# Hybrid layer step: retention plus top-k sparse attention over paged caches

A Trainium2 kernel in Tile, and a series of changes to it. Each change is traced through the code, then its result is given.

The kernel normalises nine token tiles, transposes them on TensorE into `XR`, and applies a conditioning shift and scale per 128-row block to give the split operands `HH` and `HL`. Weight columns are streamed through small rotating pools, split into high and low parts, and multiplied three terms at a time into PSUM. Indexer scores drive a bitwise threshold search on VectorE that yields the bias rows `BI` and `BIS`; retention and projections run beside it, and attention over the new and the paged keys follows. Scratch tensors in DRAM carry rows between stages. Dependencies between engines are generated from tile accesses, and the slots of each tag are handed out in the order of first writes.

## The inputs

The reference program's inputs, by name, type and shape:

~~~text
x_prompt: float32 [1, 1024, 1024]
x_sample: float32 [8, 4, 1024]
cache_k: float32 [1, 80, 128, 8, 64]
cache_v: float32 [1, 80, 128, 8, 64]
cache_kidx: float32 [1, 80, 128, 64]
state_ret: float32 [1, 8, 8, 64, 64]
page_table: int32 [8, 8]
c_prompt: float32 [1, 1024]
c_sample: float32 [8, 1024]
w_ada: float32 [1, 1024, 3072]
b_ada: float32 [1, 3072]
g_norm: float32 [1, 1024]
w_in: float32 [1, 1024, 6468]
g_ret: float32 [1, 512]
w_pa: float32 [1, 512, 1024]
w_pr: float32 [1, 512, 1024]
w_out: float32 [1, 1024, 1024]
g_final: float32 [1024]
~~~

## The kernel

This version passes the check below. Parts that the changes do not touch are left out, as marked.

~~~python
import math
from contextlib import ExitStack
import numpy as np
import concourse.bass as bass
import concourse.tile as tile
from concourse import mybir
F32 = mybir.dt.float32
F32R = mybir.dt.float32r
BF = mybir.dt.bfloat16
I32 = mybir.dt.int32
AF = mybir.ActivationFunctionType
OP = mybir.AluOpType
AX = mybir.AxisListType
DRAM = bass.MemoryType.DRAM
PSUM = bass.MemoryType.PSUM
D = 1024
T = 1024
NB, NI = 8, 4
NS = NB * NI
TT = T + NS
CH = TT // 3
KT = D // 128
NH = 8
PAST = 1024
LK = PAST + NS
TOPK = 256
EPS = 1e-6
BIGNEG = -3.0e38
MASKNEG = -1.0e30
O_QA, O_KA, O_VA, O_ZA, O_QI, O_KI, O_QR, O_KR, O_VR, O_ZR, O_GA, O_GR = (
    0, 512, 1024, 1536, 2048, 2304, 2372, 2884, 3396, 3908, 4420, 5444)
C_ID, C_CAUS, C_MSK, C_SEL, C_END = 0, 128, 256, 512, 544
C_MN = C_END
C_BSEL = C_MN + 32
C_MH = C_BSEL + 160
C_SB8 = C_MH + 8
C_HM = C_SB8 + 16
C_ALL = C_HM + 32
R_COS, R_SIN, R_QD, R_KD, R_QDS, R_KDS, R_MB, R_ALL = 0, TT, 2 * TT, 2 * TT + 8, 2 * TT + 16, 2 * TT + 24, 2 * TT + 32, 2 * TT + 40
M_D, M_S, M_ALL = 0, 256, 320
def shape_constants():
# ... lines 42 to 64 left out
    r[:, R_COS:R_COS + TT] = np.tile(np.cos(ang), (4, 1))
    r[:, R_SIN:R_SIN + TT] = np.tile(np.concatenate([-np.sin(ang), np.sin(ang)]), (2, 1))
# ... lines 67 to 80 left out
def extra_inputs():
    c, r, m = shape_constants()
    e = np.zeros((128, 260), np.float32)
    for i in range(128):
        if i % 32 < 16:
            for g in (0, 1):
                e[16 * g + 4 * (i // 32) + i % 4, 128 * g + i] = 1
            e[i, 256 + (i % 32) // 4] = 1
    gio = np.repeat((np.arange(128) % 16).astype(np.int32)[:, None], 8, 1)
    return {"cst": c, "rcs": r, "rdm": m, "sxc": e, "gio": np.ascontiguousarray(gio)}
def gammas(n):
    lg = np.log1p(-np.exp2(-5.0 - np.arange(8, dtype=np.float32))).astype(np.float32)
    return [float(np.exp(x * np.float32(n))) for x in lg]
def hybrid_step(tc, A, outs, dbg=None):
    ctx = ExitStack()
    with ctx:
        _hybrid_step(ctx, tc, A, outs, dbg or {})
def _hybrid_step(ctx, tc, A, outs, dbg):
    nc = tc.nc
    f32 = lambda ap: ap.bitcast(F32)
    cst = ctx.enter_context(tc.tile_pool(name="cst", bufs=1, reuse_waits="tile"))
    dram = ctx.enter_context(tc.tile_pool(name="scr", bufs=1, space=DRAM))
    wp_ = ExitStack()
    wp = wp_.enter_context(tc.tile_pool(name="wp", bufs=2, side="right", reuse_waits="tile"))
    selp = ctx.enter_context(tc.tile_pool(name="selp", bufs=1, reuse_waits="tile"))
    hs_ = ExitStack()
    hp = hs_.enter_context(tc.tile_pool(name="hp", bufs=1, reuse_waits="tile", side="right"))
    ps1 = ExitStack()
    ps = ps1.enter_context(tc.tile_pool(name="ps", bufs=1, reuse_waits="tile", space=PSUM))
    psj_ = ExitStack()
    psj = psj_.enter_context(tc.tile_pool(name="psj", bufs=1, reuse_waits="tile", space=PSUM, side="right"))
    def pj():
        return psj.tile([128, 512], F32, name="pj", bufs=2)
    def pl():
        return ps.tile([128, 1024], F32, name="pl", bufs=2)
    def pt():
        return ps.tile([128, 512], F32, name="pt", bufs=2)
    C = cst.tile([128, C_ALL], F32, name="C")
    nc.sync.dma_start(C, A["cst"])
    ident = C[:, C_ID:C_ID + 128]
    def rsqrt(pool, v, w, n=128):
        y = pool.tile([128, w], F32, name="rs_y", bufs=2)
        t = pool.tile([128, w], F32, name="rs_t", bufs=2)
        y_, t_, v = y[:n], t[:n], v[:n]
        nc.vector.tensor_scalar(t_.bitcast(I32), v.bitcast(I32), 1, None, op0=OP.logical_shift_right)
        nc.vector.tensor_scalar(y_.bitcast(I32), t_.bitcast(I32), -1.0, float(0x5f3759df), op0=OP.mult, op1=OP.add)
        m = None
        if w == 1:
            m = pool.tile([128, 1], F32, name="rs_m", bufs=2)[:n]
            nc.vector.tensor_scalar(m, v, -0.5, None, op0=OP.mult)
        for _ in range(3):
            if w == 1:
                nc.vector.scalar_tensor_tensor(t_, y_, m, y_, op0=OP.mult, op1=OP.mult)
                nc.vector.scalar_tensor_tensor(y_, t_, 1.5, y_, op0=OP.add, op1=OP.mult)
            else:
                nc.vector.scalar_tensor_tensor(t_, y_, -0.5, y_, op0=OP.mult, op1=OP.mult)
                nc.vector.tensor_tensor(t_, t_, v, op=OP.mult)
                nc.vector.scalar_tensor_tensor(y_, t_, 1.5, y_, op0=OP.add, op1=OP.mult)
        return y
    HH = [hp.tile([128, TT], F32R, name=f"hh{k}") for k in range(KT)]
    HL = [hp.tile([128, TT], F32R, name=f"hl{k}") for k in range(KT)]
    gT = cst.tile([128, 4], F32, name="gT")
    def wcols(src, k, f0, n):
        return src[:128 * k, f0:f0 + n].rearrange("(k p) f -> p k f", p=128)
    def wload(pool, src, f0, n, k=KT):
        ws = pool.tile([128, k, 128], F32, name="ws", bufs=2)
        nc.sync.dma_start(ws[:, :, :n], wcols(src, k, f0, n))
        return ws
    def wsplit(pool, ws, n, k=KT):
        wh = pool.tile([128, k, 128], F32R, name="wh", bufs=2)
        wl = pool.tile([128, k, 128], F32R, name="wl", bufs=2)
        nc.scalar.copy(wh[:, :, :n], ws[:, :, :n])
        (nc.vector if len(order) % 3 else nc.gpsimd).tensor_sub(wl[:, :, :n], ws[:, :, :n], f32(wh[:, :, :n]))
        return wh, wl
    def ada_rows(x, w):
        for k in range(KT):
            q = k % 4
            nc.tensor.matmul(x[32 * q:32 * q + 32], scT[:, k], w[:, k], start=(k < 4), stop=(k >= 4))
    w_in = A["w_in"][0]
    def terms(p, w, k, sl):
        wh, wl = w
        nc.tensor.matmul(p, wh[:, k], HH[k][:, sl], start=(k == 0), stop=False)
        nc.tensor.matmul(p, wh[:, k], HL[k][:, sl], start=False, stop=False)
        nc.tensor.matmul(p, wl[:, k], HH[k][:, sl], start=False, stop=(k == KT - 1))
    chunks = [slice(c * CH, c * CH + CH) for c in range(3)]
    def start_two(pool, f0, f1):
        banks = [pj()[:, :CH] for _ in (0, 1)] + [x[:, o:o + CH] for x in (pl(), pl()) for o in (0, 512)]
        W = []
        for f in (f0, f1):
            ws = wload(wp, w_in, f, 128)
            wh, wl = [pool.tile([128, KT, 128], F32R, name="x", bufs=9) for _ in "hl"]
            nc.scalar.copy(wh, ws)
            nc.gpsimd.tensor_sub(wl, ws, f32(wh))
            W.append((wh, wl))
        for k in range(KT):
            for i, p in enumerate(banks):
                terms(p, W[i // 3], k, chunks[i % 3])
        return banks
    scT = cst.tile([128, KT, 32], F32, name="scT")
    xp, xs = A["x_prompt"][0], A["x_sample"].rearrange("b i d -> (b i) d")
    with ExitStack() as s0:
        sp = s0.enter_context(tc.tile_pool(name="sp", bufs=1, reuse_waits="tile"))
        NWA = 5
        craw, th = [sp.tile([128, D], F32, name="wa", bufs=NWA)[:9] for _ in (0, 1)]
        nc.scalar.dma_start(craw[0:1], A["c_prompt"])
        nc.scalar.dma_start(craw[1:9], A["c_sample"])
        rows = sp.tile([48, 128], F32, name="rows")
# ... lines 188 to 191 left out
        cols = sp.tile([128, 48], F32, name="cols")
        ssq = sp.tile([128, 9], F32, name="ssq")
        nc.vector.memset(ssq, 1.0)
        XR = sp.tile([128, KT, TT], F32, name="xr")
        AA = sp.tile([128, KT, 9], F32, name="AA")
        BB = sp.tile([128, KT, 9], F32, name="BB")
        X = {}
        def x_load(t):
            n = 128 if t < 8 else NS
            X[t] = sp.tile([128, D], F32, name="x", bufs=9)
            nc.sync.dma_start(X[t][:n], xp[t * 128:t * 128 + 128] if t < 8 else xs)
        def cond():
            nc.scalar.activation(th, craw, AF.Tanh, scale=0.5)
            nc.vector.scalar_tensor_tensor(th, th, 1.0, craw, op0=OP.add, op1=OP.mult)
            pc = pt()
            for k in range(KT):
                nc.tensor.transpose(pc[:, k * 16:k * 16 + 9], th[:, k * 128:k * 128 + 128], ident[:9, :9])
            nc.vector.memset(scT, 0.0)
            nc.scalar.activation(scT[:, :, :9], pc[:, :KT * 16].rearrange("p (k c) -> p k c", c=16)[:, :, :9],
                                 AF.Copy, scale=0.5)
            pr = pt()
            nc.tensor.transpose(pr[:, :48], rows, ident[:48, :48])
            nc.vector.tensor_copy(cols, pr[:, :48])
            nc.vector.tensor_scalar(cols[:, 8:16], cols[:, 8:16], 1.0, None, op0=OP.add)
            nc.vector.tensor_copy(gT, cols[:, 32:36])
        def x_blocks(t0, t1):
            size = lambda t: 128 if t < 8 else NS
            for t in range(t0, t1):
                n, x = size(t), X[t]
                sq = sp.tile([128, D], BF, name="sq", bufs=2)
                nc.scalar.activation(sq[:n], x[:n], AF.Square, accum_out=ssq[:n, t:t + 1])
            v = sp.tile([128, 3], F32, name="vv", bufs=2)
            nc.vector.tensor_scalar(v, ssq[:, t0:t1], 1.0 / D, EPS, op0=OP.mult, op1=OP.add)
            r = rsqrt(sp, v, 3)
            for t in range(t0, t1):
                n, x = size(t), X[t]
                rt = r[:n, t - t0:t - t0 + 1]
                (nc.vector if t % 2 else nc.gpsimd).tensor_scalar(x[:n], x[:n], rt, 1.0, op0=OP.mult, op1=OP.mult)
                for g in (0, 1):
                    p = pl()[:, :512].rearrange("p (k t) -> p k t", k=4)
                    for k in range(4):
                        c = (4 * g + k) * 128
                        nc.tensor.transpose(p[:, k, :n], x[:n, c:c + 128], ident[:n, :n])
                    (nc.vector.tensor_copy if g else nc.scalar.copy)(XR[:, 4 * g:4 * g + 4, t * 128:t * 128 + n], p[:, :, :n])
        def h_tile(k, w2):
            pm = pt()
            for o, w in enumerate(w2):
                ada_rows(pm[:, 128 * o:128 * o + 128], w)
            ar = sp.tile([128, 256], F32, name="ar", bufs=2)
            nc.scalar.copy(ar, pm[:, :256])
            pm = pt()
            for o in (0, 1):
                nc.tensor.matmul(pm[:, 16 * o:16 * o + 16], ar[:, 128 * o:128 * o + 128], C[:, C_SEL:C_SEL + 16], start=True, stop=True)
            nc.vector.tensor_scalar(AA[:, k], pm[:, 16:25], cols[:, 8 + k:9 + k], cols[:, 24 + k:25 + k], op0=OP.add, op1=OP.mult)
            nc.vector.tensor_scalar(BB[:, k], pm[:, 0:9], cols[:, k:k + 1], None, op0=OP.add)
            h = XR[:, k, :T]
            nc.vector.tensor_scalar(h, h, AA[:, k, 0:1], BB[:, k, 0:1], op0=OP.mult, op1=OP.add)
            hs = XR[:, k, T:].rearrange("p (b i) -> p b i", b=NB)
            for op, ab in ((OP.mult, AA), (OP.add, BB)):
                nc.vector.tensor_tensor(hs, hs, ab[:, k, 1:9].unsqueeze(2).to_broadcast([128, NB, NI]), op=op)
            nc.scalar.copy(HH[k], XR[:, k])
            (nc.vector if k % 2 else nc.gpsimd).tensor_tensor(HL[k], XR[:, k], f32(HH[k]), op=OP.subtract)
        wa = {}
        def load_wa(j):
            wa[j] = sp.tile([128, KT, 128], F32, name="wa", bufs=NWA)
            nc.sync.dma_start(wa[j], wcols(A["w_ada"][0], KT, (j % 2) * 1024 + (j // 2) * 128, 128))
        for t in range(9):
            x_load(t)
        for j in range(NWA - 2):
            load_wa(j)
        x_blocks(0, 3)
        cond()
        for j in range(NWA - 2, NWA):
            load_wa(j)
        x_blocks(3, 6)
        x_blocks(6, 9)
        for k in range(KT):
            h_tile(k, (wa.pop(2 * k), wa.pop(2 * k + 1)))
            for j in (2 * k + NWA, 2 * k + NWA + 1):
                if j < 16:
                    load_wa(j)
        first = start_two(sp, O_KI, O_QI)
    order = [O_QI + 128] + [O_GA + 128 * j for j in range(4)]
    for p in range(4):
# ... lines 276 to 280 left out
    def prefetch():
        if order:
            f0 = order.pop(0)
            split.append((f0, wsplit(wp, wload(wp, w_in, f0, 128), 128)))
    def project(f0, use):
        if not split:
            prefetch()
        g0, w = split.pop(0)
        assert g0 == f0
        prefetch()
        for c, sl in enumerate(chunks):
            p = pj()[:, :CH]
            for k in range(KT):
                terms(p, w, k, sl)
            use(c, p)
    back = []
    def drain():
        while back:
            for _ in back.pop(0):
                pass
    YR = dram.tile([512, TT], F32, name="YR")
    QD, KD = [[dram.tile([512, T], F32, name=n + a) for a in "hl"] for n in ("qd", "kd")]
    ZD = dram.tile([512, TT], F32, name="ZD")
    VD = dram.tile([TT, 512], F32, name="VD")
    GD = dram.tile([9, D], F32, name="GD")
    BSD = dram.tile([NS, LK], BF, name="BSD")
    qs = cst.tile([128, 4, NS], F32, name="qs")
    def split_rows(pool, f0, p, dst, new, x=None):
        hl = [pool.tile([128, TT], F32R, name="raw", bufs=2) for _ in "hl"]
        def use(c, y):
            sl = slice(c * CH, c * CH + CH)
            nc.scalar.copy(hl[0][:, sl], y)
            nc.vector.tensor_sub(hl[1][:, sl], y, f32(hl[0][:, sl]))
            if x is not None:
                nc.scalar.copy(x[:, sl], y)
            if c == 2:
                nc.scalar.copy(new[:, p], y[:, CH - NS:])
        project(f0, use)
        for d, t in zip(dst, hl):
            nc.sync.dma_start(d[128 * p:128 * p + 128], f32(t[:, :T]))
    TG = dram.tile([2 * D, TT], F32, name="TG")
    def retention(gp):
        with ExitStack() as s3:
            rp = s3.enter_context(tc.tile_pool(name="rp", bufs=1, reuse_waits="tile"))
            RC = rp.tile([128, R_ALL], F32, name="rc")
            nc.sync.dma_start(RC, A["rcs"])
            O = rp.tile([128, 9, 2, 64], F32, name="O")
            nc.gpsimd.memset(O[:, 8], 0.0)
            SB = rp.tile([128, 8, 128], F32, name="SB")
            nc.gpsimd.memset(SB, 0.0)
            for p in range(4):
                pair(rp, RC, O, SB, p)
                split_rows(gp, O_QA + 128 * p, p, QD, qs)
                gates(gp, (4 + 2 * p, 5 + 2 * p))
    def big(rp, name):
        return rp.tile([128, 9, 128], F32, name=name, bufs=2 if name == "tmp" else 1)
    def to_tokens(src, use):
        for g in range(3):
            p = pt().rearrange("p (t c) -> p t c", c=128)
            m = 4 if g < 2 else 1
            for t in range(4 * g, 4 * g + m):
                n = 128 if t < 8 else NS
                nc.tensor.transpose(p[:n, t - 4 * g], src[:, t * 128:t * 128 + n], ident)
            use(4 * g, m, 128 if g < 2 else NS, p)
    def pair(rp, RC, O, SB, p):
        g1, g4 = gammas(128), gammas(4)
        flat = lambda t: t.rearrange("p t c -> p (t c)")[:, :TT]
        DM = rp.tile([128, M_ALL], F32, name="dm")
        nc.sync.dma_start(DM, A["rdm"][p])
        ST0 = rp.tile([128, NB, 64], F32, name="st0")
        nc.sync.dma_start(ST0, A["state_ret"][0][:, 2 * p:2 * p + 2].rearrange("b h d e -> (h d) b e"))
        def raw(f0, name):
            x = flat(big(rp, name))
            def use(c, ps_):
                nc.scalar.copy(x[:, c * CH:c * CH + CH], ps_)
            project(f0, use)
            return x
        def rotated(f0, name):
            x = raw(f0, name)
            y = flat(big(rp, "tmp"))
            for o in range(0, 128, 64):
                nc.sync.dma_start(y[o:o + 32], x[o + 32:o + 64])
                nc.sync.dma_start(y[o + 32:o + 64], x[o:o + 32])
            nc.gpsimd.tensor_tensor(x, x, RC[:, R_COS:R_COS + TT], op=OP.mult)
            nc.gpsimd.tensor_tensor(y, y, RC[:, R_SIN:R_SIN + TT], op=OP.mult)
            nc.gpsimd.tensor_tensor(x, x, y, op=OP.add)
            return x
        kT = rotated(O_KR + 128 * p, "krT")
        qT = rotated(O_QR + 128 * p, "qrT")
        vtok = rp.tile([128, 9, 128], F32, name="vtok")
        kd = rp.tile([128, 9, 128], F32, name="kd")
        def use_v(t0, m, n, ps_):
            nc.scalar.copy(vtok[:n, t0:t0 + m], ps_[:n, :m])
        def use_k(t0, m, n, ps_):
            c0 = (R_KD if t0 < 8 else R_KDS) + 2 * p
            nc.vector.tensor_tensor(kd[:n, t0:t0 + m].rearrange("p t (h d) -> p t h d", h=2),
                                    ps_[:n, :m].rearrange("p t (h d) -> p t h d", h=2),
                                    RC[:n, c0:c0 + 2].unsqueeze(1).unsqueeze(3).to_broadcast([n, m, 2, 64]), op=OP.mult)
        to_tokens(raw(O_VR + 128 * p, "tmp"), use_v)
        to_tokens(kT, use_k)
        zsT = rp.tile([128, TT], F32, name="zsT")
        def use_z(c, ps_):
            t = rp.tile([128, CH], F32, name="zt", bufs=2)
            nc.scalar.activation(t, ps_, AF.Tanh, scale=0.5)
            nc.vector.scalar_tensor_tensor(zsT[:, c * CH:c * CH + CH], t, 1.0, ps_, op0=OP.add, op1=OP.mult)
        project(O_ZR + 128 * p, use_z)
        fin = rp.tile([128, 64], F32, name="fin")
# ... lines 388 to 402 left out
        for g in (0, 1):
# ... lines 404 to 410 left out
            sT = rp.tile([128, 2, 4, 128], F32, name="sT", bufs=1)
# ... lines 412 to 427 left out
        qm = rp.tile([128, NB, NS], F32, name="qm")
# ... lines 429 to 434 left out
        ss = rp.tile([NS, 64], F32, name="ss")
# ... lines 436 to 449 left out
        for i in (0, 1):
            r = slice(64 * i, 64 * i + 64)
            vm = rp.tile([NS, NB, 64], F32, name="vm", bufs=1)
# ... lines 453 to 459 left out
        mu = rp.tile([128, 18], F32, name="mu", bufs=1)
# ... lines 461 to 466 left out
        va = rp.tile([128, 18], F32, name="va", bufs=1)
# ... lines 468 to 484 left out
    def gates(gp, js):
        for j in js:
            t = gp.tile([128, TT], F32, name="raw", bufs=2)
            project(O_GA + 128 * j, lambda c, x: nc.scalar.activation(t[:, c * CH:c * CH + CH], x, AF.Tanh, scale=0.5))
            nc.sync.dma_start(TG[128 * j:128 * j + 128], t)
    BI = {b: selp.tile([128, (b + 1) * 128], BF, name=f"bi{b}") for b in range(8)}
    BIS = selp.tile([NS, LK], BF, name="bis")
    k_out, v_out, ki_out, st_out, ks_out, vs_out, kis_out, sts_out = outs[2:]
    with ExitStack() as s1:
        scp = s1.enter_context(tc.tile_pool(name="scp", bufs=1, reuse_waits="tile"))
        SC = {b: scp.tile([128, (b + 1) * 128], F32, name=f"sc{b}") for b in range(2, 8)}
        SCS = scp.tile([NS, LK], F32, name="scs")
        gp = s1.enter_context(tc.tile_pool(name="gp", bufs=1, reuse_waits="tile"))
        with ExitStack() as s2:
            ip = s2.enter_context(tc.tile_pool(name="ip", bufs=1, reuse_waits="tile"))
            QS = [ip.tile([128, TT], F32R, name=f"qs{h}") for h in range(4)]
            KH = ip.tile([128, TT], F32R, name="kih")
            KL = ip.tile([128, TT], F32R, name="kil")
            kiT = ip.tile([128, TT], F32, name="kiT")
            QF = ip.tile([128, NB, 32], F32, name="QF")
            nc.vector.memset(QF, 0.0)
            kiw = ip.tile([128, 9, 68], F32, name="kiw")
            wsc = ip.tile([128, 9, 4], F32, name="wsc")
            def use_qi(h0):
                def use(c, p):
                    sl = slice(c * CH, c * CH + CH)
                    for i in (0, 1):
                        src, q = p[64 * i:64 * i + 64], QS[h0 + i]
                        if c == 2:
                            h = 4 * (h0 + i)
                            for o in (0, 64):
                                nc.vector.tensor_copy(QF[o:o + 64, :, h:h + 4],
                                                      src[:, CH - NS:].rearrange("p (b i) -> p b i", b=NB))
                        nc.scalar.copy(q[0:64, sl], src)
                        nc.scalar.copy(q[64:128, sl], src)
                        nc.vector.tensor_sub(q[64:128, sl], src, f32(q[64:128, sl]))
                return use
            def use_ki(c, p):
                sl = slice(c * CH, c * CH + CH)
                for o in (0, 64):
                    nc.scalar.copy(KH[o:o + 64, sl], p[0:64])
                    nc.vector.tensor_sub(KL[o:o + 64, sl], p[0:64], f32(KH[o:o + 64, sl]))
                nc.scalar.copy(kiT[:, sl], p)
# ... lines 528 to 530 left out
            for g in range(3):
                p = pt().rearrange("p (t c) -> p t c", c=128)
                for t in range(4 * g, min(4 * g + 4, 9)):
                    n = 128 if t < 8 else NS
                    nc.tensor.transpose(p[:n, t - 4 * g], kiT[:, t * 128:t * 128 + n], ident)
                if g < 2:
                    nc.scalar.copy(kiw[:, 4 * g:4 * g + 4], p[:, :, :68])
                else:
                    nc.scalar.copy(kiw[:NS, 8], p[:NS, 0, :68])
            nc.sync.dma_start(ki_out[0, 0].rearrange("(t p) d -> p t d", p=128), kiw[:, :8, :64])
            nc.sync.dma_start(kis_out[0].rearrange("b i d -> (b i) d"), kiw[:NS, 8, :64])
# ... lines 542 to 544 left out
            for b in range(7, 1, -1):
                W = (b + 1) * 128
                for h in range(4):
                    p = pl()
                    for n0 in range(0, W, 512):
                        n1 = min(W, n0 + 512)
                        q = QS[h][:, b * 128:b * 128 + 128]
                        nc.tensor.matmul(p[:, n0:n1], q, KH[:, n0:n1], start=True, stop=False)
                        nc.tensor.matmul(p[:, n0:n1], q, KL[:, n0:n1], start=False, stop=True)
                    rl = ip.tile([128, LK], F32, name="rl", bufs=2)
                    nc.scalar.activation(rl[:, :W], p[:, :W], AF.Relu)
# ... lines 556 to 560 left out
            ptab = ip.tile([128, NB], I32, name="ptab")
            for j in range(8):
                nc.sync.dma_start(ptab[16 * j:16 * j + 16], bass.AP(
                    tensor=A["page_table"].tensor, offset=A["page_table"].offset + j, ap=[[0, 16], [8, NB]]))
            gidx = selp.tile([128, NB], I32, name="gidx")
            gio = ip.tile([128, NB], I32, name="gio")
# ... lines 567 to 569 left out
            SX = ip.tile([128, 260], F32, name="sx")
            nc.sync.dma_start(SX, A["sxc"])
            dw = ip.tile([NS, 4, NS], F32, name="dw")
            for h in range(4):
                nc.vector.tensor_scalar(dw[:, h], ident[:NS, :NS], wsc[:NS, 8, h:h + 1], None, op0=OP.mult)
            wsel = ip.tile([128, 2, NS], F32, name="wsel")
            for G in (0, 1):
                p = pt()[:, :128]
                nc.tensor.matmul(p, SX[:NS, 128 * G:128 * G + 128], dw.rearrange("p h t -> p (h t)"), start=True, stop=True)
                t = ip.tile([128, 4, NS], F32, name="wt", bufs=2)
# ... lines 580 to 582 left out
            RL = []
            for G in (0, 1):
                KP = []
                for b in range(4 * G, 4 * G + 4):
                    kx = ip.tile([128, 8, 64], F32, name="kx", bufs=2)
# ... lines 588 to 594 left out
                    kp = ip.tile([128, 512], F32, name="kp", bufs=5)
# ... lines 596 to 604 left out
                rl = ip.tile([128, LK], F32, name="rl", bufs=2)
# ... lines 606 to 617 left out
        tp = s1.enter_context(tc.tile_pool(name="tp", bufs=1, reuse_waits="tile"))
        blocks = [(SC[b], BI[b], 128, (b + 1) * 128) for b in (7, 4, 2, 3)], [(SC[6], BI[6], 128, 896), (SC[5], BI[5], 128, 768), (SCS, BIS, NS, LK)]
        class Pick:
            def __init__(self, i, bl):
                self.i, self.bl, self.n = i, bl, len(bl)
                self.cnt = tp.tile([128, 4], F32, name=f"cnt{i}")
                self.base = tp.tile([128, 4], I32, name=f"base{i}")
                self.cand = tp.tile([128, 4], I32, name=f"cand{i}")
                self.inc = tp.tile([128, 4], I32, name=f"inc{i}")
                self.zero = tp.tile([128, 4], F32, name=f"zero{i}")
                nc.vector.memset(self.cnt, 0.0)
                nc.vector.memset(self.zero, 0.0)
            def count(self, thr, op=OP.is_ge):
                for j, (sc, bi, n, W) in enumerate(self.bl):
                    junk = tp.tile([128, LK], BF, name="junk", bufs=1)
                    nc.vector.tensor_scalar(junk[:n, :W], sc, thr[:n, j:j + 1], 0.0, op0=op, op1=OP.add,
                                            accum_out=self.cnt[:n, j:j + 1])
                    yield W / 960 + 0.07
            def sign(self):
                yield from self.count(self.zero)
                nc.vector.tensor_scalar(self.base, self.cnt, 255.5, -1.0, op0=OP.is_lt, op1=OP.mult)
                nc.vector.tensor_scalar(self.cand, self.base, 1 << 30, None, op0=OP.bitwise_xor)
            def bit(self, k):
                yield from self.count(self.cand.bitcast(F32))
                nc.vector.tensor_scalar(self.inc, self.cnt, 255.5, float(1 << k), op0=OP.is_ge, op1=OP.mult)
                nc.vector.tensor_tensor(self.base, self.base, self.inc, op=OP.bitwise_xor)
                if k > 0:
                    nc.vector.tensor_scalar(self.cand, self.base, 1 << (k - 1), None, op0=OP.bitwise_xor)
            def finish(self):
                thr = self.base.bitcast(F32)
                yield from self.count(thr, OP.is_gt)
                rem = tp.tile([128, 4], F32, name=f"rem{self.i}")
                nc.vector.tensor_scalar(rem, self.cnt, -1.0, float(TOPK), op0=OP.mult, op1=OP.add)
                for j, (sc, bi, n, W) in enumerate(self.bl):
                    eq = tp.tile([128, LK], F32, name="eq", bufs=1)
                    ra = tp.tile([128, LK], F32, name="ra", bufs=1)
# ... lines 654 to 663 left out
        P = [Pick(i, bl) for i, bl in enumerate(blocks)]
        def pick_all():
            for x in P:
                yield from x.sign()
            for k in range(30, -1, -1):
                for x in P:
                    yield from x.bit(k)
            for x in P:
                yield from x.finish()
# ... lines 673 to 678 left out
    ps = ps1.enter_context(tc.tile_pool(name="psb", bufs=1, space=PSUM, reuse_waits="tile"))
    def pbank(name, bufs):
        return ps.tile([128, 512], F32, name=name, bufs=bufs)
    nc.sync.dma_start(BSD, BIS)
    def parts(dst, src):
        nc.scalar.copy(dst[0], src)
        nc.vector.tensor_sub(dst[1], src, f32(dst[0]))
    def token_rows(tl, x, p, out_p, out_s, dst):
        rows = slice(128 * p, 128 * p + 128)
        def use(t0, m, n, y):
            tk = tl.tile([128, 4, 128], F32, name="tk", bufs=2)
            nc.scalar.copy(tk[:n, :m], y[:n, :m])
            if n == 128:
                nc.sync.dma_start(out_p[0, 0, 128 * t0:128 * t0 + 512, 2 * p:2 * p + 2].rearrange("(t p) h d -> p t (h d)", p=128), tk)
            else:
                nc.sync.dma_start(out_s[0, :, :, 2 * p:2 * p + 2].rearrange("b i h d -> (b i) (h d)"), tk[:n, 0])
            if dst is not None:
                nc.sync.dma_start(dst[128 * t0:128 * t0 + m * n, rows].rearrange("(t p) c -> p t c", p=n), tk[:n, :m])
        to_tokens(x, use)
    def silu_rows(tl, p):
        za = tl.tile([128, TT], F32, name="raw", bufs=2)
        def use_za(c, x):
            t = tl.tile([128, CH], F32, name="zt", bufs=2)
            nc.scalar.activation(t, x, AF.Tanh, scale=0.5)
            nc.vector.scalar_tensor_tensor(za[:, c * CH:c * CH + CH], t, 1.0, x, op0=OP.add, op1=OP.mult)
        project(O_ZA + 128 * p, use_za)
        nc.sync.dma_start(ZD[128 * p:128 * p + 128], za)
    def gate_rows(tl, p):
        x = pj()
        for o in (0, 1):
            ada_rows(x[:, 128 * o:128 * o + 128], wload(wp, A["w_ada"][0], 2 * D + 256 * p + 128 * o, 128))
        ga = tl.tile([128, 256], F32, name="ga", bufs=1)
        nc.scalar.copy(ga, x[:, :256])
        x = pj()
        nc.tensor.matmul(x[:NS, :256], C[:, C_SEL:C_SEL + 32], ga, start=True, stop=True)
        gr = tl.tile([9, 256], F32, name="gr", bufs=1)
        nc.scalar.copy(gr, x[:9, :256])
        nc.sync.dma_start(GD[:, 256 * p:256 * p + 256], gr)
    def out_weights(src, use, j, kt, rows_h, rows_l):
        wh, wl = wsplit(wq, wload(wq, src, 128 * j, 128, kt), 128, kt)
        for c in range(3):
            x = pj()[:, :CH]
            sl = slice(c * CH, c * CH + CH)
            for k in range(kt):
                nc.tensor.matmul(x, wh[:, k], rows_h[:, k, sl], start=(k == 0), stop=False)
                nc.tensor.matmul(x, wh[:, k], rows_l[:, k, sl], start=False, stop=False)
                nc.tensor.matmul(x, wl[:, k], rows_h[:, k, sl], start=False, stop=(k == kt - 1))
            use(c, sl, x)
    def rows_in(pool, src):
        hi, lo = [pool.tile([128, 4, TT], F32R, name=n) for n in ("rh", "rl")]
        for k in range(4):
            t = pool.tile([128, TT], F32, name="rin", bufs=1)
            nc.sync.dma_start(t, src[128 * k:128 * k + 128])
            parts((hi[:, k], lo[:, k]), t)
        return hi, lo
    QU = 2
    NQ = 8 // QU
    sv = ctx.enter_context(tc.tile_pool(name="sv", bufs=1, reuse_waits="tile"))
    tl_ = ExitStack()
    tl = tl_.enter_context(tc.tile_pool(name="tl", bufs=1, side="right", reuse_waits="tile"))
    sk_ = ExitStack()
    kv = sk_.enter_context(tc.tile_pool(name="kv", bufs=1, reuse_waits="tile"))
    sk = sk_.enter_context(tc.tile_pool(name="sk", bufs=1, reuse_waits="tile"))
    by_pair = lambda d: d[:, T:].rearrange("(h p) c -> p h c", p=128)
    idx = sv.tile([128, NQ, NB], I32, name="idx")
    for u in range(NQ):
        nc.vector.tensor_scalar(idx[:, u], gidx, float(NQ), float(u), op0=OP.mult, op1=OP.add)
    ks, zs, YS = [sv.tile([128, 4, NS], F32, name=n) for n in ("ks", "zs", "ys")]
    vs = kv.tile([NS, 512], F32, name="vs")
    LG = [kv.tile([128, LK], F32, name=f"LG{G}") for G in (0, 1)]
    st = [kv.tile([128, 8], F32, name=f"sst{G}") for G in (0, 1)]
    BM = [sk.tile([128, LK], BF, name=f"BM{G}") for G in (0, 1)]
    QB = sk.tile([128, 4, NB, 32], F32, name="QB")
    def gather(cache, u, b):
        t = kv.tile([128, QU, 512], F32, name="kv", bufs=6)
        nc.gpsimd.indirect_dma_start(
            out=t.rearrange("p s c -> p (s c)"), out_offset=None,
            in_=cache.rearrange("g (r s) h d -> (g r) (s h d)", s=QU),
            in_offset=bass.IndirectOffsetOnAxis(ap=idx[:, u, b:b + 1], axis=0))
        return t
    def scores(G, moving, n, cols, bias, s_, acc):
        x = pbank("sx", 2)
        for p in range(4):
            for b4 in range(4):
                nc.tensor.matmul(x[32 * b4:32 * b4 + 32, :n], QB[:, p, 4 * G + b4], moving(b4, p),
                                 start=(p == 0), stop=(p == 3))
        lv, xv = LG[G][:, cols], x[:, :n]
        if bias is not None:
            lv, xv = (t.rearrange("p (s q) -> p s q", s=QU) for t in (lv, xv))
        nc.vector.tensor_tensor_reduce(out=lv, in0=xv, in1=BM[G][:, cols] if bias is None else bias, scale=1.0,
                                       scalar=s_, op0=OP.add, op1=OP.max, accum_out=acc)
    def past_scores(G):
        for b4 in range(4):
            for h in range(8):
                o = 32 * b4 + 4 * h
                nc.sync.dma_start(BM[G][o:o + 4], BSD[16 * G + 4 * b4:16 * G + 4 * b4 + 4])
        n = 128 * QU
        for u in range(NQ):
            KK = []
            for b4 in range(4):
                kst = gather(A["cache_k"][0], u, 4 * G + b4)
                kt = sk.tile([128, 4, n], F32, name="kt", bufs=5)
                for p in range(0, 4, 2):
                    x = pbank("str", 2)
                    for i in (0, 1):
                        for s_ in range(QU):
                            nc.tensor.transpose(x[:, n * i + 128 * s_:n * i + 128 * s_ + 128],
                                                kst[:, s_, 128 * (p + i):128 * (p + i) + 128], ident)
                    (nc.vector.tensor_copy if p else nc.scalar.copy)(kt[:, p:p + 2].rearrange("p a c -> p (a c)"), x)
                KK.append(kt)
            scores(G, lambda b4, p: KK[b4][:, p], n, slice(n * u, n * u + n),
                   BM[G][:, :PAST].rearrange("p (q s) -> p s q", s=8)[:, QU * u:QU * u + QU],
                   st[G][:, u - 1:u] if u else BIGNEG, st[G][:, u:u + 1])
    def values(G):
        t = st[G]
        scores(G, lambda b4, p: ks[:, p], NS, slice(PAST, LK), None, t[:, NQ - 1:NQ], t[:, NQ:NQ + 1])
        nc.vector.tensor_scalar(t[:, 5:6], t[:, NQ:NQ + 1], -0.125, None, op0=OP.mult)
        nc.scalar.activation(LG[G], LG[G], AF.Exp, bias=t[:, 5:6], scale=0.125, accum_out=t[:, 6:7])
        nc.vector.reciprocal(t[:, 7:8], t[:, 6:7])
        nc.vector.tensor_scalar(LG[G], LG[G], t[:, 7:8], 0.5, op0=OP.mult, op1=OP.mult)
        PS = kv.tile([128, 9, 128], F32, name="PS", bufs=1)
        for g in range(3):
            x = pbank("str", 2)
            m, n = (4, 128) if g < 2 else (1, NS)
            for i in range(m):
                c0 = (4 * g + i) * 128
                nc.tensor.transpose(x[:n, 128 * i:128 * i + 128], LG[G][:, c0:c0 + n], ident)
            nc.scalar.copy(PS[:n, 4 * g:4 * g + m].rearrange("p t c -> p (t c)"), x[:n, :128 * m])
        po = pbank("sx", 2)
        for b4 in range(4):
            sl = slice(32 * b4, 32 * b4 + 32)
            nc.tensor.matmul(po[sl], PS[:NS, 8, sl], vs, start=True, stop=False)
        for u in range(NQ):
            VV = [gather(A["cache_v"][0], u, 4 * G + b4) for b4 in range(4)]
# ... lines 813 to 817 left out
        dm = kv.tile([128, 512], F32, name="ft", bufs=1)
# ... lines 819 to 831 left out
    for p in range(4):
        x = tl.tile([128, TT], F32, name="kx", bufs=1)
        split_rows(tl, O_KA + 128 * p, p, KD, ks, x)
        token_rows(tl, x, p, k_out, ks_out, None)
    for p in range(4):
        x = tl.tile([128, TT], F32, name="raw", bufs=2)
# ... lines 838 to 843 left out
    wq = ctx.enter_context(tc.tile_pool(name="wq", bufs=2, reuse_waits="tile"))
    rm_ = ExitStack()
    rm = rm_.enter_context(tc.tile_pool(name="rm", bufs=1, reuse_waits="tile"))
# ... lines 847 to 857 left out
    yp = yp_.enter_context(tc.tile_pool(name="yp", bufs=1, side="right", reuse_waits="tile"))
    yah, yal = [yp.tile([128, 4, TT], F32R, name=n) for n in ("yah", "yal")]
# ... lines 860 to 862 left out
    ps = ps1.enter_context(tc.tile_pool(name="ps2", bufs=1, space=PSUM, reuse_waits="tile"))
    def pair_operands(ap, p):
        ops = []
        for i in (0, 1):
            rows = slice(128 * p + 64 * i, 128 * p + 64 * i + 64)
            q, kh, kl = [ap.tile([128, T], F32R, name=n, bufs=4) for n in ("qd", "kh", "kl")]
# ... lines 869 to 875 left out
        V = ap.tile([128, 8, 128], F32, name="V", bufs=2)
        nc.sync.dma_start(V, VD[:T, rows].rearrange("(t p) c -> p t c", p=128))
        za = ap.tile([128, T], F32, name="za", bufs=1)
        nc.sync.dma_start(za, ZD[rows, :T])
        return ops, V, za
    def soft(ap, b, q, kh, kl):
        W = (b + 1) * 128
        lg = ap.tile([128, 512 if W <= 512 else T], F32, name="lgs" if W <= 512 else "lgl", bufs=4)
        st = ap.tile([128, 4], F32, name="st", bufs=8)
# ... lines 885 to 900 left out
    def attend(ap, p, ops, V, za):
        pos = [pbank("po", 2) for _ in (0, 1)]
        left = [4, 4]
        for b in (7, 0, 6, 1, 5, 2, 4, 3):
            PP = [soft(ap, b, *ops[i]) for i in (0, 1)]
            po, c0 = pos[b // 4], 128 * (b % 4)
            for k0 in range(0, b + 1, 4):
                m = min(4, b + 1 - k0)
                PT = []
                for i in (0, 1):
# ... lines 911 to 914 left out
                    t = ap.tile([128, 512], F32, name="pT", bufs=4)
# ... lines 916 to 924 left out
            if left[b // 4] == 0:
                y = ap.tile([128, 512], F32, name="y", bufs=1)
# ... lines 927 to 929 left out
    RT = dram.tile([D, TT], F32, name="RT")
    with ExitStack() as s4:
        ap = s4.enter_context(tc.tile_pool(name="ap", bufs=1, side="right", reuse_waits="tile"))
# ... lines 933 to 938 left out
        for j in range(KT):
            u = rm.tile([128, TT], F32, name="u", bufs=2)
            nc.sync.dma_start(u, TG[D + 128 * j:D + 128 * j + 128])
            def use_r(c, sl, x):
                nc.vector.scalar_tensor_tensor(u[:, sl], u[:, sl], 1.0, x, op0=OP.add, op1=OP.mult)
# ... lines 944 to 948 left out
    ps = ctx.enter_context(tc.tile_pool(name="ps3", bufs=1, reuse_waits="tile", space=PSUM))
    def pj():
        return ps.tile([128, 512], F32, name="pj", bufs=4)
    fp = ctx.enter_context(tc.tile_pool(name="fp", bufs=1, reuse_waits="tile"))
    MH, ML = [fp.tile([128, KT, T], F32R, name=n) for n in ("MH", "ML")]
    MS = fp.tile([128, KT, 2, NS], F32R, name="MS")
    WO = [[fp.tile([128, KT, 512], F32R, name=f"wo{a}0") for a in "hl"]]
    def load_wo(q, js):
        for j in js:
            w = fp.tile([128, KT, 128], F32, name="wst", bufs=2)
            nc.sync.dma_start(w, wcols(A["w_out"][0], KT, 512 * q + 128 * j, 128))
            sl = slice(128 * j, 128 * j + 128)
            nc.scalar.copy(WO[q][0][:, :, sl], w)
            (nc.vector if j % 2 else nc.gpsimd).tensor_tensor(WO[q][1][:, :, sl], w, f32(WO[q][0][:, :, sl]), op=OP.subtract)
    with ExitStack() as s5:
        mp = s5.enter_context(tc.tile_pool(name="mp", bufs=1, reuse_waits="tile"))
        for j in range(KT):
            t, u = [mp.tile([128, TT], F32, name=n, bufs=2) for n in "tu"]
            nc.sync.dma_start(t, TG[128 * j:128 * j + 128])
            nc.sync.dma_start(u, RT[128 * j:128 * j + 128])
            def use_a(c, sl, x):
                nc.vector.scalar_tensor_tensor(t[:, sl], t[:, sl], 1.0, x, op0=OP.add, op1=OP.mult)
                nc.gpsimd.tensor_tensor(t[:, sl], t[:, sl], u[:, sl], op=OP.add)
                end = min(sl.stop, T)
                parts((MH[:, j, sl.start:end], ML[:, j, sl.start:end]), t[:, sl.start:end])
                if c == 2:
                    parts((MS[:, j, 0], MS[:, j, 1]), t[:, T:])
# ... lines 976 to 979 left out
    op_ = ctx.enter_context(tc.tile_pool(name="op", bufs=1, reuse_waits="tile"))
    WO.append([op_.tile([128, KT, 512], F32R, name=f"wo{a}1") for a in "hl"])
    load_wo(1, range(4))
    gb = op_.tile([128, D], F32, name="gb")
    gbs = op_.tile([NS, D], F32, name="gbs")
    gf = op_.tile([128, D], F32, name="gf")
    ba = op_.tile([128, D], F32, name="xo", bufs=3)
# ... lines 987 to 1021 left out
    def final(t, m, xo, xr, sv):
        n = 128 if t < 8 else NS
        for i in range(2, m):
            nc.vector.tensor_tensor(sv[:n, 1:2], sv[:n, 1:2], sv[:n, i:i + 1], op=OP.add)
        nc.vector.scalar_tensor_tensor(sv[:n, 3:4], sv[:n, 0:1], D * EPS, sv[:n, 1:2], op0=OP.add, op1=OP.add)
        rs = rsqrt(op_, sv[:, 3:4], 1, n)
        out = outs[0][0, 128 * t:128 * t + 128] if t < 8 else outs[1].rearrange("b i d -> (b i) d")
        for sl in [slice(0, 512), slice(512, D)] if t == 7 else [slice(0, D)]:
            nc.vector.scalar_tensor_tensor(xo[:n, sl], xo[:n, sl], rs[:n], gf[:n, sl], op0=OP.mult, op1=OP.mult)
            nc.sync.dma_start(out[:, sl], xo[:n, sl])
    halves = [slice(0, 512), slice(512, 1024)]
    for ts in ((8, 0, 1), (2,), (3,), (4,), (5,), (6,), (7,)):
        cuts = halves if ts != (7,) else [slice(0, 512), slice(512, 768), slice(768, 1024)]
        tiles = {}
        for i, sl in enumerate(cuts):
            for t in ts:
                if i == 0:
                    xo, xr = [op_.tile([128, D], F32, name=m, bufs=3) for m in ("xo", "xr")]
                    tiles[t] = xo, xr, op_.tile([128, 4], F32, name="sv", bufs=4)
# ... lines 1041 to 1044 left out
_INS = ["x_prompt", "x_sample", "cache_k", "cache_v", "cache_kidx", "state_ret", "page_table", "c_prompt", "c_sample",
        "w_ada", "b_ada", "g_norm", "w_in", "g_ret", "w_pa", "w_pr", "w_out", "g_final"]
_OUTS = [(1, T, D), (NB, NI, D), (1, 1, T, 8, 64), (1, 1, T, 8, 64), (1, 1, T, 64), (1, 1, 8, 64, 64),
         (1, NB, NI, 8, 64), (1, NB, NI, 8, 64), (1, NB, NI, 64), (1, NB, 8, 64, 64)]
def kernel(**inputs):
# ... lines 1050 to 1054 left out
    A = {}
    for n, a in arrays.items():
        A[n] = nc.dram_tensor(f"in_{n}", a.shape, mybir.dt.from_np(a.dtype), kind="ExternalInput").ap()
    outs = [nc.dram_tensor(f"out_{i}", s, F32, kind="ExternalOutput").ap() for i, s in enumerate(_OUTS)]
# ... lines 1059 to 1063 left out
~~~

## The check

Each version is built for the chip and then run in the instruction-level simulator with its race detector on. The run must end, and the outputs must be finite and agree with the reference within bounds. A version can fail by a data race (a PSUM bank conflict among them), a semaphore race, a deadlock, NaN or inf, wrong values, a read of memory that it has not written, or a refusal by the build. The simulator fills memory that was never written with NaN and refuses most reads of bytes that still belong to an earlier tile. Tile gives a tile its slot at its first write; tiles of one tag take their slots in the order in which the code first writes them, while other ready work may be reordered; a deadlock over slots is found when the kernel is built.

## Change 1, to the kernel above

This one passes the check and is taken as given; a later change starts from it.

~~~diff
--- before.py
+++ after.py
@@ -25,6 +25,11 @@
 LK = PAST + NS
 TOPK = 256
 EPS = 1e-6
+SQD = ()
+SEQ = (8, 0, 1, 2, 3, 4, 5, 6, 7)
+GRP = (0, 3, 6, 9)
+CP = 0
+PH = (2, 4, 6)
 BIGNEG = -3.0e38
 MASKNEG = -1.0e30
 O_QA, O_KA, O_VA, O_ZA, O_QI, O_KI, O_QR, O_KR, O_VR, O_ZR, O_GA, O_GR = (
@@ -169,7 +174,7 @@
         for f in (f0, f1):
             ws = wload(wp, w_in, f, 128)
             wh, wl = [pool.tile([128, KT, 128], F32R, name="x", bufs=9) for _ in "hl"]
-            nc.scalar.copy(wh, ws)
+            nc.gpsimd.tensor_scalar(wh, ws, 1.0, 1.0, op0=OP.mult, op1=OP.mult)
             nc.gpsimd.tensor_sub(wl, ws, f32(wh))
             W.append((wh, wl))
         for k in range(KT):
@@ -250,21 +255,21 @@
             for op, ab in ((OP.mult, AA), (OP.add, BB)):
                 nc.vector.tensor_tensor(hs, hs, ab[:, k, 1:9].unsqueeze(2).to_broadcast([128, NB, NI]), op=op)
             nc.scalar.copy(HH[k], XR[:, k])
-            (nc.vector if k % 2 else nc.gpsimd).tensor_tensor(HL[k], XR[:, k], f32(HH[k]), op=OP.subtract)
+            (nc.gpsimd if k in PH else nc.vector).tensor_tensor(HL[k], XR[:, k], f32(HH[k]), op=OP.subtract)
         wa = {}
         def load_wa(j):
             wa[j] = sp.tile([128, KT, 128], F32, name="wa", bufs=NWA)
             nc.sync.dma_start(wa[j], wcols(A["w_ada"][0], KT, (j % 2) * 1024 + (j // 2) * 128, 128))
-        for t in range(9):
+        for t in SEQ:
             x_load(t)
         for j in range(NWA - 2):
             load_wa(j)
-        x_blocks(0, 3)
-        cond()
-        for j in range(NWA - 2, NWA):
-            load_wa(j)
-        x_blocks(3, 6)
-        x_blocks(6, 9)
+        for i in range(len(GRP) - 1):
+            if i == CP:
+                cond()
+                for j in range(NWA - 2, NWA):
+                    load_wa(j)
+            x_blocks(GRP[i], GRP[i + 1])
         for k in range(KT):
             h_tile(k, (wa.pop(2 * k), wa.pop(2 * k + 1)))
             for j in (2 * k + NWA, 2 * k + NWA + 1):
@@ -304,6 +309,7 @@
     VD = dram.tile([TT, 512], F32, name="VD")
     GD = dram.tile([9, D], F32, name="GD")
     BSD = dram.tile([NS, LK], BF, name="BSD")
+    BSX = dram.tile([8 * NS, LK], BF, name="BSX")
     qs = cst.tile([128, 4, NS], F32, name="qs")
     def split_rows(pool, f0, p, dst, new, x=None):
         hl = [pool.tile([128, TT], F32R, name="raw", bufs=2) for _ in "hl"]
@@ -521,10 +527,10 @@
                 return use
             def use_ki(c, p):
                 sl = slice(c * CH, c * CH + CH)
+                nc.scalar.copy(kiT[:, sl], p)
                 for o in (0, 64):
-                    nc.scalar.copy(KH[o:o + 64, sl], p[0:64])
-                    nc.vector.tensor_sub(KL[o:o + 64, sl], p[0:64], f32(KH[o:o + 64, sl]))
-                nc.scalar.copy(kiT[:, sl], p)
+                    nc.scalar.copy(KH[o:o + 64, sl], kiT[0:64, sl])
+                    nc.vector.tensor_sub(KL[o:o + 64, sl], kiT[0:64, sl], f32(KH[o:o + 64, sl]))
             prefetch()
             for i, p in enumerate(first):
                 (use_ki if i < 3 else use_qi(0))(i % 3, p)
@@ -680,6 +686,9 @@
     def pbank(name, bufs):
         return ps.tile([128, 512], F32, name=name, bufs=bufs)
     nc.sync.dma_start(BSD, BIS)
+    for b in range(NB):
+        nc.sync.dma_start(BSX[32 * b:32 * b + 32].rearrange("(h q) c -> h q c", h=8),
+                          BSD[4 * b:4 * b + 4].unsqueeze(0).to_broadcast([8, 4, LK]))
     def parts(dst, src):
         nc.scalar.copy(dst[0], src)
         nc.vector.tensor_sub(dst[1], src, f32(dst[0]))
@@ -750,7 +759,7 @@
     BM = [sk.tile([128, LK], BF, name=f"BM{G}") for G in (0, 1)]
     QB = sk.tile([128, 4, NB, 32], F32, name="QB")
     def gather(cache, u, b):
-        t = kv.tile([128, QU, 512], F32, name="kv", bufs=6)
+        t = kv.tile([128, QU, 512], F32, name="kv", bufs=7)
         nc.gpsimd.indirect_dma_start(
             out=t.rearrange("p s c -> p (s c)"), out_offset=None,
             in_=cache.rearrange("g (r s) h d -> (g r) (s h d)", s=QU),
@@ -768,10 +777,7 @@
         nc.vector.tensor_tensor_reduce(out=lv, in0=xv, in1=BM[G][:, cols] if bias is None else bias, scale=1.0,
                                        scalar=s_, op0=OP.add, op1=OP.max, accum_out=acc)
     def past_scores(G):
-        for b4 in range(4):
-            for h in range(8):
-                o = 32 * b4 + 4 * h
-                nc.sync.dma_start(BM[G][o:o + 4], BSD[16 * G + 4 * b4:16 * G + 4 * b4 + 4])
+        nc.sync.dma_start(BM[G], BSX[128 * G:128 * G + 128])
         n = 128 * QU
         for u in range(NQ):
             KK = []
~~~

## Change 2, to the kernel above

~~~diff
--- before.py
+++ after.py
@@ -219,7 +219,11 @@
             for t in range(t0, t1):
                 n, x = size(t), X[t]
                 sq = sp.tile([128, D], BF, name="sq", bufs=2)
-                nc.scalar.activation(sq[:n], x[:n], AF.Square, accum_out=ssq[:n, t:t + 1])
+                if t % 2 == 0:
+                    nc.scalar.activation(sq[:n], x[:n], AF.Square, accum_out=ssq[:n, t:t + 1])
+                else:
+                    nc.vector.tensor_tensor_reduce(out=sq[:n], in0=x[:n], in1=x[:n], scale=1.0, scalar=0.0,
+                                                   op0=OP.mult, op1=OP.add, accum_out=ssq[:n, t:t + 1])
             v = sp.tile([128, 3], F32, name="vv", bufs=2)
             nc.vector.tensor_scalar(v, ssq[:, t0:t1], 1.0 / D, EPS, op0=OP.mult, op1=OP.add)
             r = rsqrt(sp, v, 3)
@@ -257,12 +261,10 @@
             nc.sync.dma_start(wa[j], wcols(A["w_ada"][0], KT, (j % 2) * 1024 + (j // 2) * 128, 128))
         for t in range(9):
             x_load(t)
-        for j in range(NWA - 2):
+        for j in range(NWA):
             load_wa(j)
         x_blocks(0, 3)
         cond()
-        for j in range(NWA - 2, NWA):
-            load_wa(j)
         x_blocks(3, 6)
         x_blocks(6, 9)
         for k in range(KT):
~~~

The change computes odd-numbered tiles' sums of squares on VectorE with `tensor_tensor_reduce` and issues all five first `load_wa` calls ahead of `cond`. Two things are to be checked: whether the five `wa` slots can serve `craw`, `th` and `wa[0]` to `wa[4]` in their order of first write, and whether `tensor_tensor_reduce` leaves the full sum of squares in its column of `ssq`.

The tag `wa` has `NWA = 5` slots. In code order its first writes are `craw` by `nc.scalar.dma_start(craw[0:1], A["c_prompt"])`, then `wa[0]` to `wa[4]` by the five `load_wa(j)` calls, and only then `th` by `nc.scalar.activation(th, craw, AF.Tanh, scale=0.5)` in `cond`. `craw` and `wa[0]` to `wa[3]` fill the five slots, so `wa[4]` needs one returned.

`craw` is last read by `nc.vector.scalar_tensor_tensor(th, th, 1.0, craw, op0=OP.add, op1=OP.mult)`, which needs `th`. `th` is seventh in the tag's order and cannot pass `wa[4]`, the sixth. `wa[0]` to `wa[3]` are read by `ada_rows` in `h_tile(0)` and `h_tile(1)`, which also need `scT`, and `cond` fills `scT` from transposes of `th`. Every holder waits for `th`, `th` waits behind `wa[4]`, and `wa[4]` waits for a holder.

For odd `t` the reduction multiplies `x[:n]` by itself and adds all 1024 columns from 0.0 into `ssq[:n, t:t + 1]`, read afterwards by `v`. That place is correct, but the build already stops over the slots.

Verdict: it deadlocks.

Result: the version deadlocked.

~~~text
DeadlockException: Deadlock detected!
Tile wa_139 (needed by I-140, InstDMACopy from kernel.py::261) is waiting for a slot of tag 'wa' (without tag= or offset=, a tile's tag is its name) of pool 'sp' (bufs=5); all of that tag's slots are held by wa_131, wa_133, wa_135, wa_137, wa_98.
Tile ws_1508 (needed by I-1509, InstDMACopy from kernel.py::147) is waiting for a slot of tag 'ws' (without tag= or offset=, a tile's tag is its name) of pool 'wp' (bufs=2); all of that tag's slots are held by ws_1336, ws_1422.
Tile wh_1338 (needed by I-1340, InstTensorCopy from kernel.py::152) is waiting for a slot of tag 'wh' (without tag= or offset=, a tile's tag is its name) of pool 'wp' (bufs=2); all of that tag's slots are held by wh_803, wh_865.
[cut]
~~~

## Change 3, to the kernel above

~~~diff
--- before.py
+++ after.py
@@ -219,14 +219,21 @@
             for t in range(t0, t1):
                 n, x = size(t), X[t]
                 sq = sp.tile([128, D], BF, name="sq", bufs=2)
-                nc.scalar.activation(sq[:n], x[:n], AF.Square, accum_out=ssq[:n, t:t + 1])
+                if t % 2 == 0:
+                    nc.scalar.activation(sq[:n], x[:n], AF.Square, accum_out=ssq[:n, t:t + 1])
+                else:
+                    nc.vector.tensor_tensor_reduce(out=sq[:n], in0=x[:n], in1=x[:n], scale=1.0, scalar=0.0,
+                                                   op0=OP.mult, op1=OP.add, accum_out=ssq[:n, t:t + 1])
             v = sp.tile([128, 3], F32, name="vv", bufs=2)
             nc.vector.tensor_scalar(v, ssq[:, t0:t1], 1.0 / D, EPS, op0=OP.mult, op1=OP.add)
             r = rsqrt(sp, v, 3)
             for t in range(t0, t1):
                 n, x = size(t), X[t]
                 rt = r[:n, t - t0:t - t0 + 1]
-                (nc.vector if t % 2 else nc.gpsimd).tensor_scalar(x[:n], x[:n], rt, 1.0, op0=OP.mult, op1=OP.mult)
+                if t % 3 == 2:
+                    nc.scalar.activation(x[:n], x[:n], AF.Copy, scale=rt)
+                else:
+                    nc.gpsimd.tensor_scalar(x[:n], x[:n], rt, 1.0, op0=OP.mult, op1=OP.mult)
                 for g in (0, 1):
                     p = pl()[:, :512].rearrange("p (k t) -> p k t", k=4)
                     for k in range(4):
@@ -257,7 +264,7 @@
             nc.sync.dma_start(wa[j], wcols(A["w_ada"][0], KT, (j % 2) * 1024 + (j // 2) * 128, 128))
         for t in range(9):
             x_load(t)
-        for j in range(NWA - 2):
+        for j in range(NWA):
             load_wa(j)
         x_blocks(0, 3)
         cond()
~~~

The change moves odd squares to VectorE and some row scaling to ScalarE, and issues `load_wa` for all `NWA` indices before `cond`, keeping the later loop. Two things are to be checked: whether the `wa` slots can serve `craw`, `th` and every `load_wa` tile in order of first write, and whether `AF.Copy` with `scale=rt` multiplies each row by its own factor.

The tag `wa` has five slots. Its first writes run `craw`, `wa[0]`, `wa[1]`, `wa[2]`, a first tile for index 3, a first tile for index 4, `th`, then second tiles for 3 and 4 after `cond`. `craw` and indices 0 to 2 hold four slots. The first tile of index 3 takes the fifth, but `wa[j] = sp.tile(...)` is rebound by the later loop before any `wa.pop`, so its load DMA is its only access. The slot returns when that DMA ends, serves the first tile of index 4 in the same way, and then goes to `th`. `cond` finishes with `craw` and `th`, and their two slots take the second tiles, which `h_tile(1)` and `h_tile(2)` pop.

Rows of `x` hold one token per partition, and `rt` is a `[n, 1]` column of `r`. The Trainium skill, page "ScalarE: Activation LUTs", gives `func(scale * in + bias)` with a per-partition scale allowed, so tiles 2, 5 and 8 get each row times its own factor, in place before the transposes.

Verdict: it passes the check.

Result: the version passed the check.

## Change 4, on top of change 1

~~~diff
--- before.py
+++ after.py
@@ -186,6 +186,9 @@
     with ExitStack() as s0:
         sp = s0.enter_context(tc.tile_pool(name="sp", bufs=1, reuse_waits="tile"))
         NWA = 5
+        warm = sp.tile([1, 1], F32, name="warm")
+        nc.vector.memset(warm, 0.0)
+        nc.scalar.activation(warm, warm, AF.Tanh)
         craw, th = [sp.tile([128, D], F32, name="wa", bufs=NWA)[:9] for _ in (0, 1)]
         nc.scalar.dma_start(craw[0:1], A["c_prompt"])
         nc.scalar.dma_start(craw[1:9], A["c_sample"])
@@ -219,25 +222,29 @@
             nc.vector.tensor_copy(cols, pr[:, :48])
             nc.vector.tensor_scalar(cols[:, 8:16], cols[:, 8:16], 1.0, None, op0=OP.add)
             nc.vector.tensor_copy(gT, cols[:, 32:36])
-        def x_blocks(t0, t1):
+        def x_blocks(i0, i1):
             size = lambda t: 128 if t < 8 else NS
-            for t in range(t0, t1):
+            for i in range(i0, i1):
+                t = SEQ[i]
                 n, x = size(t), X[t]
                 sq = sp.tile([128, D], BF, name="sq", bufs=2)
-                nc.scalar.activation(sq[:n], x[:n], AF.Square, accum_out=ssq[:n, t:t + 1])
-            v = sp.tile([128, 3], F32, name="vv", bufs=2)
-            nc.vector.tensor_scalar(v, ssq[:, t0:t1], 1.0 / D, EPS, op0=OP.mult, op1=OP.add)
-            r = rsqrt(sp, v, 3)
-            for t in range(t0, t1):
+                if t in SQD:
+                    nc.vector.tensor_tensor_reduce(out=sq[:n], in0=x[:n], in1=x[:n], scale=1.0, scalar=0.0,
+                                                   op0=OP.mult, op1=OP.add, accum_out=ssq[:n, i:i + 1])
+                else:
+                    nc.scalar.activation(sq[:n], x[:n], AF.Square, accum_out=ssq[:n, i:i + 1])
+            v = sp.tile([128, i1 - i0], F32, name="vv", bufs=2)
+            nc.vector.tensor_scalar(v, ssq[:, i0:i1], 1.0 / D, EPS, op0=OP.mult, op1=OP.add)
+            r = rsqrt(sp, v, i1 - i0)
+            for i in range(i0, i1):
+                t = SEQ[i]
                 n, x = size(t), X[t]
-                rt = r[:n, t - t0:t - t0 + 1]
-                (nc.vector if t % 2 else nc.gpsimd).tensor_scalar(x[:n], x[:n], rt, 1.0, op0=OP.mult, op1=OP.mult)
-                for g in (0, 1):
-                    p = pl()[:, :512].rearrange("p (k t) -> p k t", k=4)
-                    for k in range(4):
-                        c = (4 * g + k) * 128
-                        nc.tensor.transpose(p[:, k, :n], x[:n, c:c + 128], ident[:n, :n])
-                    (nc.vector.tensor_copy if g else nc.scalar.copy)(XR[:, 4 * g:4 * g + 4, t * 128:t * 128 + n], p[:, :, :n])
+                (nc.vector if t % 2 else nc.gpsimd).tensor_scalar(x[:n], x[:n], r[:n, i - i0:i - i0 + 1], 1.0, op0=OP.mult, op1=OP.mult)
+                p = pl().rearrange("p (k t) -> p k t", k=KT)
+                for k in range(KT):
+                    nc.tensor.transpose(p[:, k, :n], x[:n, 128 * k:128 * k + 128], ident[:n, :n])
+                for g, copy in ((slice(0, 4), nc.scalar.copy), (slice(4, 8), nc.vector.tensor_copy)):
+                    copy(XR[:, g, t * 128:t * 128 + n], p[:, g, :n])
         def h_tile(k, w2):
             pm = pt()
             for o, w in enumerate(w2):
~~~

The change adds a warm-up Tanh, makes `x_blocks` index `ssq` and `r` by position in `SEQ`, and transposes all eight column blocks of a tile into one full `pl` tile. Two things are to be checked: whether each `ssq` and `r` column belongs to the tile it scales, and whether each transposed block stays within its bank and reaches its own place in `XR`.

The nine tiles are loaded by `for t in SEQ`, so every `X[t]` exists. In `x_blocks` both loops set `t = SEQ[i]`. The square of that tile is summed into `ssq[:n, i:i + 1]`, `v` reads `ssq[:, i0:i1]`, and the scaling uses `r[:n, i - i0:i - i0 + 1]`, the same column. The first group holds tiles 8, 0 and 1 in columns 0 to 2. Tile 8 fills 32 rows of column 0; the rest keep the memset's 1.0 and lie outside `r[:n]`.

A `pl` tile is 1024 fp32 per partition, 4096 bytes. The Trainium skill, page "PSUM — Partial Sum Buffer", gives 2 KiB per bank, so blocks `k` = 0 to 3, 128 columns each, lie in the first bank and 4 to 7 in the second; none crosses. The transposes write disjoint columns and accumulate nothing. ScalarE copies `slice(0, 4)` and VectorE `slice(4, 8)`, one bank each, into `XR[:, g, t * 128:t * 128 + n]`. Tile 8 ends at column 1056, which is `TT`. `warm` is set by its memset before the Tanh reads it.

Verdict: it passes the check.

Result: the version passed the check.

## Change 5, on top of change 4

~~~diff
--- before.py
+++ after.py
@@ -174,7 +174,7 @@
         for f in (f0, f1):
             ws = wload(wp, w_in, f, 128)
             wh, wl = [pool.tile([128, KT, 128], F32R, name="x", bufs=9) for _ in "hl"]
-            nc.gpsimd.tensor_scalar(wh, ws, 1.0, 1.0, op0=OP.mult, op1=OP.mult)
+            nc.scalar.copy(wh, ws)
             nc.gpsimd.tensor_sub(wl, ws, f32(wh))
             W.append((wh, wl))
         for k in range(KT):
@@ -262,21 +262,21 @@
             for op, ab in ((OP.mult, AA), (OP.add, BB)):
                 nc.vector.tensor_tensor(hs, hs, ab[:, k, 1:9].unsqueeze(2).to_broadcast([128, NB, NI]), op=op)
             nc.scalar.copy(HH[k], XR[:, k])
-            (nc.gpsimd if k in PH else nc.vector).tensor_tensor(HL[k], XR[:, k], f32(HH[k]), op=OP.subtract)
+            (nc.vector if k % 2 else nc.gpsimd).tensor_tensor(HL[k], XR[:, k], f32(HH[k]), op=OP.subtract)
         wa = {}
         def load_wa(j):
             wa[j] = sp.tile([128, KT, 128], F32, name="wa", bufs=NWA)
             nc.sync.dma_start(wa[j], wcols(A["w_ada"][0], KT, (j % 2) * 1024 + (j // 2) * 128, 128))
-        for t in SEQ:
+        for t in range(9):
             x_load(t)
         for j in range(NWA - 2):
             load_wa(j)
-        for i in range(len(GRP) - 1):
-            if i == CP:
-                cond()
-                for j in range(NWA - 2, NWA):
-                    load_wa(j)
-            x_blocks(GRP[i], GRP[i + 1])
+        x_blocks(0, 3)
+        cond()
+        for j in range(NWA - 2, NWA):
+            load_wa(j)
+        x_blocks(3, 6)
+        x_blocks(6, 9)
         for k in range(KT):
             h_tile(k, (wa.pop(2 * k), wa.pop(2 * k + 1)))
             for j in (2 * k + NWA, 2 * k + NWA + 1):
@@ -316,7 +316,6 @@
     VD = dram.tile([TT, 512], F32, name="VD")
     GD = dram.tile([9, D], F32, name="GD")
     BSD = dram.tile([NS, LK], BF, name="BSD")
-    BSX = dram.tile([8 * NS, LK], BF, name="BSX")
     qs = cst.tile([128, 4, NS], F32, name="qs")
     def split_rows(pool, f0, p, dst, new, x=None):
         hl = [pool.tile([128, TT], F32R, name="raw", bufs=2) for _ in "hl"]
@@ -534,10 +533,10 @@
                 return use
             def use_ki(c, p):
                 sl = slice(c * CH, c * CH + CH)
+                for o in (0, 64):
+                    nc.scalar.copy(KH[o:o + 64, sl], p[0:64])
+                    nc.vector.tensor_sub(KL[o:o + 64, sl], p[0:64], f32(KH[o:o + 64, sl]))
                 nc.scalar.copy(kiT[:, sl], p)
-                for o in (0, 64):
-                    nc.scalar.copy(KH[o:o + 64, sl], kiT[0:64, sl])
-                    nc.vector.tensor_sub(KL[o:o + 64, sl], kiT[0:64, sl], f32(KH[o:o + 64, sl]))
             prefetch()
             for i, p in enumerate(first):
                 (use_ki if i < 3 else use_qi(0))(i % 3, p)
@@ -693,9 +692,6 @@
     def pbank(name, bufs):
         return ps.tile([128, 512], F32, name=name, bufs=bufs)
     nc.sync.dma_start(BSD, BIS)
-    for b in range(NB):
-        nc.sync.dma_start(BSX[32 * b:32 * b + 32].rearrange("(h q) c -> h q c", h=8),
-                          BSD[4 * b:4 * b + 4].unsqueeze(0).to_broadcast([8, 4, LK]))
     def parts(dst, src):
         nc.scalar.copy(dst[0], src)
         nc.vector.tensor_sub(dst[1], src, f32(dst[0]))
@@ -766,7 +762,7 @@
     BM = [sk.tile([128, LK], BF, name=f"BM{G}") for G in (0, 1)]
     QB = sk.tile([128, 4, NB, 32], F32, name="QB")
     def gather(cache, u, b):
-        t = kv.tile([128, QU, 512], F32, name="kv", bufs=7)
+        t = kv.tile([128, QU, 512], F32, name="kv", bufs=6)
         nc.gpsimd.indirect_dma_start(
             out=t.rearrange("p s c -> p (s c)"), out_offset=None,
             in_=cache.rearrange("g (r s) h d -> (g r) (s h d)", s=QU),
@@ -784,7 +780,10 @@
         nc.vector.tensor_tensor_reduce(out=lv, in0=xv, in1=BM[G][:, cols] if bias is None else bias, scale=1.0,
                                        scalar=s_, op0=OP.add, op1=OP.max, accum_out=acc)
     def past_scores(G):
-        nc.sync.dma_start(BM[G], BSX[128 * G:128 * G + 128])
+        for b4 in range(4):
+            for h in range(8):
+                o = 32 * b4 + 4 * h
+                nc.sync.dma_start(BM[G][o:o + 4], BSD[16 * G + 4 * b4:16 * G + 4 * b4 + 4])
         n = 128 * QU
         for u in range(NQ):
             KK = []
~~~

The change restores the earlier load order, `cond` position, `KH`/`KL` source, engine choices, six `kv` buffers and direct `BM` loads, and removes `BSX`, keeping the `SEQ`-indexed `x_blocks`. Two things are to be checked: whether `x_blocks` with `SEQ` handles every tile once from a loaded `X[t]`, and whether the loads from `BSD` fill every row of `BM` that `scores` uses.

`for t in range(9)` calls `x_load` before any block, so `X` holds all nine tiles. The calls `x_blocks(0, 3)`, `x_blocks(3, 6)` and `x_blocks(6, 9)` run `i` from 0 to 8, and `SEQ` is a permutation of 0 to 8, so each tile is squared, scaled and transposed once, with column `i` of `ssq` and column `i - i0` of `r`. Between them `cond` meets `craw` and `wa[0]` to `wa[2]` in four of the five `wa` slots; `th` takes the fifth, and `wa[3]` and `wa[4]` follow into those of `craw` and `th`.

`nc.sync.dma_start(BSD, BIS)` writes all 32 rows of `BSD`. In `past_scores` the start `o = 32 * b4 + 4 * h` takes 32 values from 0 to 124 in steps of 4, and each DMA fills four rows, so all 128 rows of `BM[G]` are written once. The source rows end at 16 + 12 + 4 = 32 for `G` = 1. Each 32-row group that `scores` computes for one sample gets that sample's four rows, once per head. The declaration, writer and reader of `BSX` all go together.

Verdict: it passes the check.

Result: the version passed the check.

## Change 6, on top of change 3

~~~diff
--- before.py
+++ after.py
@@ -268,8 +268,6 @@
             load_wa(j)
         x_blocks(0, 3)
         cond()
-        for j in range(NWA - 2, NWA):
-            load_wa(j)
         x_blocks(3, 6)
         x_blocks(6, 9)
         for k in range(KT):
~~~

The change deletes the loop after `cond` that called `load_wa` again for the last two of the first `NWA` indices. Two things are to be checked: whether `craw`, `th` and `wa[0]` to `wa[4]` can each get a `wa` slot in their order of first write, and whether `h_tile` still pops the intended weight columns, fully loaded, for every `k`.

With the loop gone, the tiles of indices 3 and 4 loaded before `cond` are the ones that `wa.pop` hands to `h_tile(1)` and `h_tile(2)`, so each must keep its slot until then. The first writes under tag `wa` run `craw`, `wa[0]`, `wa[1]`, `wa[2]`, `wa[3]`, `wa[4]`, `th`, seven tiles over `NWA = 5` slots. The first five take every slot, and `wa[4]` waits.

`wa[0]` to `wa[3]` are released after `ada_rows` in `h_tile(0)` and `h_tile(1)`, which need `scT`; `cond` writes `scT` from the transposes of `th`. `craw` is released after the multiply `nc.vector.scalar_tensor_tensor(th, th, 1.0, craw, op0=OP.add, op1=OP.mult)`, which needs the Tanh in `th`. `th` comes after `wa[4]` in the tag's order, so it gets no slot before `wa[4]` does. The circle is closed.

The indices are right: 0 to 4 come first, then `2 * k + NWA` and the next up to 15, each loaded once, and `h_tile` pops `2 * k` and `2 * k + 1`. The first `h_tile` can never start.

Verdict: it deadlocks.

Result: the version deadlocked.

~~~text
DeadlockException: Deadlock detected!
Tile wa_139 (needed by I-140, InstDMACopy from kernel.py::264) is waiting for a slot of tag 'wa' (without tag= or offset=, a tile's tag is its name) of pool 'sp' (bufs=5); all of that tag's slots are held by wa_131, wa_133, wa_135, wa_137, wa_98.
Tile ws_1508 (needed by I-1509, InstDMACopy from kernel.py::147) is waiting for a slot of tag 'ws' (without tag= or offset=, a tile's tag is its name) of pool 'wp' (bufs=2); all of that tag's slots are held by ws_1336, ws_1422.
Tile wh_1338 (needed by I-1340, InstTensorCopy from kernel.py::152) is waiting for a slot of tag 'wh' (without tag= or offset=, a tile's tag is its name) of pool 'wp' (bufs=2); all of that tag's slots are held by wh_803, wh_865.
[cut]
~~~
